# A change to a kernel

A Trainium2 kernel in Tile. Each change is traced through the code before it is run; then its result is given, and at the end why.

## The inputs

From the reference program:

~~~python
D_MODEL = 1024
BATCH = 1
SEQ = 512
DEPTH = 1
CTX_LEN = 256
GRID_W = 64
D_MIX = D_MODEL
D_CONV = D_MIX // 2
D_RWKV = D_MIX - D_CONV
RWKV_HEAD = 64
RWKV_HEADS = D_RWKV // RWKV_HEAD
W_LORA = 64
A_LORA = 64
G_LORA = 128
N_DIR = 2
D_FF = ((8 * D_MODEL // 3 + 127) // 128) * 128
PROJ = 3 * D_CONV + 3 * D_RWKV + W_LORA + A_LORA + G_LORA
RMS_EPS = 1e-6
GN_EPS = 64e-5
DECAY_SCALE = math.exp(-0.5)
MIX_WIDTH = D_MODEL
HG_HEADS = 4
HG_DK = 128
HG_DV = 128
HG_KEY_WIDTH = HG_HEADS * HG_DK
HG_VAL_WIDTH = HG_HEADS * HG_DV
HG_CHUNK = 64
ATT_HEADS = 8
ATT_KV_HEADS = 2
ATT_GROUP = ATT_HEADS // ATT_KV_HEADS
ATT_HD = 64
ATT_Q_WIDTH = ATT_HEADS * ATT_HD
ATT_KV_WIDTH = ATT_KV_HEADS * ATT_HD
WINDOW = 128
ATT_BLOCK = 128
HG_COLS = 2 * HG_KEY_WIDTH + 2 * HG_VAL_WIDTH
ATT_COLS = ATT_Q_WIDTH + 2 * ATT_KV_WIDTH
IN_COLS = HG_COLS + ATT_COLS
D_FF_2 = 2816
CONV_W = 3
EPS = 1e-6
_drawn_inputs = setup_inputs
def setup_inputs(seed=0):
    out = dict(first_inputs(seed))
    for name, value in second_inputs(seed + 1).items():
        if name != "x":
            out[name + "_2"] = value
    return out
def setup_inputs(seed=0):
    import zlib
    import numpy as np
    out = dict(_drawn_inputs(seed))
    spreads = {}
    factors = {'ctx': 3.706,
     'c_ctx': 8.0,
     'rw_w_up': 3.573,
     'rw_k_k': 8.0,
     'rw_k_a': 5.677,
     'rw_ln_g': 3.886,
     'rw_ln_b': 8.0,
     'ffn_conv_b': 8.0,
     'b_attn_2': 3.978,
     'hg_norm_w_2': 5.973,
     'sinks_2': 8.0,
     'norm_ffn_w_2': 3.902,
     'conv_b_2': 5.795,
     'final_norm_w_2': 2.865}
    for name, (base, spread) in spreads.items():
        noise = np.random.default_rng([zlib.crc32(name.encode()), seed]).standard_normal(out[name].shape)
        drawn = base * np.exp(spread * noise) if base else spread * noise
        out[name] = __import__('jax').numpy.asarray(drawn.astype(out[name].dtype))
    for name, factor in factors.items():
        out[name] = (out[name] * factor).astype(out[name].dtype)
    return out
~~~

## The kernel

This version passes the check below. Parts that the changes do not touch are left out, as marked.

~~~python
# ... lines 1 to 5 stand in the diff
from concourse import mybir
F32 = mybir.dt.float32
F32R = mybir.dt.float32r
I32 = mybir.dt.int32
AF = mybir.ActivationFunctionType
ALU = mybir.AluOpType
AX = mybir.AxisListType
PSUM = bass.MemoryType.PSUM
P = 128
NX = 512
NC_ = 256
NT = NX + NC_
KD = 8
FF = 22
CDEC = math.exp(-0.5)
VEC = {}
# ... lines 22 to 36 left out
def lay(I):
# ... lines 38 to 40 left out
    def chan(a):
        a = np.asarray(a).reshape(-1, a.shape[-1])
        r, n = a.shape
# ... lines 44 to 76 left out
    o["whi"] = np.ascontiguousarray(g["w_in_2"][0][:, 1024:1536].reshape(4, 2, P, 512).transpose(0, 2, 1, 3))
# ... lines 78 to 97 left out
    tri = np.zeros((P, 8, P), f)
    ss, tt = np.arange(P)[:, None], np.arange(P)[None, :]
    for l in range(7):
        m = 64 >> l
        tri[:, l] = (ss // (2 * m) == tt // (2 * m)) & (ss % (2 * m) < m) & (tt % (2 * m) >= m)
    tri[:, 7] = ss == tt
# ... lines 104 to 110 stand in the diff
        if self.dbg_ is not None:
            self.dbg_(name, ap)
    def v(self, name, i=0, n=1):
        o, _ = VEC[name]
        return self.vec[:, o + i:o + i + n]
# ... lines 116 to 118 left out
    def wsplit(self, ap, kc, n, sub=None):
        nc = self.nc
        sub = sub or kc
        his, los = [], []
        for i in range(0, kc, sub):
            m = min(sub, kc - i)
            w = self.wp.tile([P, m, n], F32, tag="w", name="w", bufs=self.wbufs)
            nc.sync.dma_start(out=w, in_=ap[:, i:i + m, :])
            hi = self.wp.tile([P, m, n], F32R, tag="whi", name="whi", bufs=self.wsbufs)
            lo = self.wp.tile([P, m, n], F32R, tag="wlo", name="wlo", bufs=self.wsbufs)
            self.split(hi, lo, w)
            his.append(hi)
            los.append(lo)
        return lambda k: (his[k // sub][:, k % sub, :], los[k // sub][:, k % sub, :])
    def mm3(self, out, terms, first=True, last=True):
        nc = self.nc
        n = len(terms)
        for i, (lh, ll, rh, rl) in enumerate(terms):
            nc.tensor.matmul(out, lh, rh, start=(first and i == 0), stop=False)
            nc.tensor.matmul(out, lh, rl, start=False, stop=False)
            nc.tensor.matmul(out, ll, rh, start=False, stop=(last and i == n - 1))
    def psax(self, n=512, name="px"):
        return self.ps.tile([P, n], F32, tag="ax", name=name, bufs=self.axbufs)
    def psmm(self, n=512, name="pm"):
        return self.ps.tile([P, n], F32, tag="mm", name=name, bufs=self.mmbufs)
    def split(self, hi, lo, src):
        self.nc.scalar.activation(out=hi, in_=src, func=AF.Copy)
        self.nc.vector.tensor_tensor(out=lo, in0=src, in1=hi.bitcast(F32), op=ALU.subtract)
    def rsqrt_bc(self, acc, T, inv_n, eps, pool, tag="rs"):
        nc = self.nc
        nj = T // P
# ... lines 150 to 153 left out
        nc.vector.tensor_scalar(out=m, in0=s, scalar1=inv_n, scalar2=eps, op0=ALU.mult, op1=ALU.add)
        r = pool.tile([P, nj], F32, tag=tag + "r", name="nr", bufs=2)
        nc.gpsimd.tensor_tensor(out=r, in0=m, in1=self.mhalf[:, 0:nj], op=ALU.pow)
        d = pool.tile([P, nj, P], F32, tag=tag + "d", name="nd", bufs=1)
        nc.vector.tensor_tensor(out=d, in0=self.c("ident").unsqueeze(1).to_broadcast([P, nj, P]), in1=r.unsqueeze(2).to_broadcast([P, nj, P]), op=ALU.mult)
# ... lines 159 to 172 stand in the diff
            yield
        nc.scalar.activation(out=row, in_=pm, func=AF.Copy)
        pt = ps.tile([P, P], F32, tag=pstag, name="adat", bufs=psbufs)
        nc.tensor.transpose(pt, row, self.c("ident"))
        ab = self.v("ada_b", 4 * q, 4)
        nc.vector.tensor_tensor(out=self.mod[:, 4 * q:4 * q + 4, :], in0=pt.rearrange("p (j i) -> p j i", i=32)[:, :, 0:2], in1=ab.unsqueeze(2).to_broadcast([P, 4, 2]), op=ALU.add)
    def pool(self, es, name, **k):
        return es.enter_context(self.tc.tile_pool(name=name, bufs=1, reuse_waits="tile", **k))
    def psum(self, es, name, side="left"):
        return self.pool(es, name, space=PSUM, side=side)
    def build(self):
        tc = self.tc
        with ExitStack() as es:
            self.dr = es.enter_context(tc.tile_pool(name="dr", bufs=1, space=bass.MemoryType.DRAM))
            p0 = self.p0 = self.pool(es, "p0", side="left")
# ... lines 188 to 194 left out
            with ExitStack() as er:
                r0 = self.r0 = self.pool(er, "r0", side="left")
                self.vt = r0.tile([P, 6, 512], F32, name="vt")
                self.lin = [r0.tile([P, NT], F32R, name=f"lin{i}") for i in range(2)]
                self.sg = r0.tile([P, NX], F32, name="sg")
                self.rD, self.kD, self.kkD = [[self.dr.tile([P, n], F32, name=f"{t}D{j}") for j in range(4)] for t, n in (("r", NX), ("k", NT), ("kk", NT))]
                st = lambda p, name, shape: p.tile([P] + shape, F32, name=name)
                KB = [st(r0, f"KB0{d}", [12, 2, 64]) for d in range(2)]
                KR = [st(r0, f"KR0{d}", [1280]) for d in range(2)]
                XT0, XT1 = self.XT0, _ = st(r0, "XT0", [24, 64]), zxb[:, 5:8, :].rearrange("p a (b c) -> p (a b) c", c=64)
                self.sets = [{"KB": KB, "KR": KR, "XT": (XT0, XT1, XT0, None)[j]} for j in range(4)]
                hc = [r0.tile([P, 6, NC_], F32R, tag=f"KB1{d}", name="hc", bufs=1) for d in range(2)]
                hc.append(r0.tile([P, 5, NC_], F32R, tag="KR10", name="hc", bufs=1))
                hc = [t[:, i, :] for t in hc for i in range(t.shape[1])]
                self.hc = [hc[:KD], hc[KD:2 * KD]]
                self.hb, self.kah, self.rkh = st(r0, "hb", [16]), st(r0, "kah", [2, 4]), st(r0, "rkh", [4, 2])
# ... lines 211 to 226 left out
    def sets1(self):
        r0 = self.r0
        KB = [r0.tile([P, 12, 2, 64], F32, tag=f"KB1{d}", name=f"KB1{d}", bufs=1) for d in range(2)]
        KR = [r0.tile([P, 1280], F32, tag=f"KR1{d}", name=f"KR1{d}", bufs=1) for d in range(2)]
        for j in (1, 3):
            self.sets[j].update(KB=KB, KR=KR)
    def t3(self, name, tag):
        return self.pp.tile([P, 780], F32, tag=tag, name=name, bufs=1)[:, 0:NT]
    def proj(self):
        nc, A, r1, p0 = self.nc, self.A, self.r1, self.p0
# ... lines 237 to 239 left out
        cc = self.pp.tile([P, KD, 2], F32, tag="bo", name="cc", bufs=2)
        nc.sync.dma_start(out=cc, in_=A["cc"])
        for k in range(KD):
            e = nc.scalar if k % 2 else nc.sync
            e.dma_start(out=xT[1][k], in_=A["cT"][:, k, :])
            e.dma_start(out=xT[0][k], in_=A["xT"][:, k, :])
        nc.scalar.dma_start(out=self.cst[:, 0:na], in_=A["cst"][:, 0:na])
        nc.scalar.dma_start(out=self.vec, in_=A["vec"])
        nc.scalar.dma_start(out=self.cst[:, na:], in_=A["cst"][:, na:])
        nc.gpsimd.memset(self.mhalf, -0.5)
        nc.gpsimd.memset(self.scz, 0.0)
        th = self.pp.tile([P, KD, 2], F32, tag="bo", name="th", bufs=2)
        nc.scalar.activation(out=th, in_=cc, func=AF.Tanh, scale=0.5)
        nc.vector.tensor_scalar(out=th, in0=th, scalar1=0.5, scalar2=0.5, op0=ALU.mult, op1=ALU.add)
        nc.vector.tensor_tensor(out=self.scz[:, :, 0:2], in0=th, in1=cc, op=ALU.mult)
        ht = [f"h{t}{k}" for k in range(KD) for t in ("hi", "lo")]
        slots = [r1.tile([P, 1, 512], F32, tag=t, name="adaw", bufs=1) for t in ht]
        k4 = lambda t: [t[:, i * 512:(i + 1) * 512].unsqueeze(1) for i in range(t.shape[1] // 512)]
        slots += [self.vt[:, i:i + 1, :] for i in range(6)]
        slots += k4(self.XT0.rearrange("p a b -> p (a b)")) + k4(self.sets[0]["KR"][0]) + k4(self.sets[0]["KR"][1])
# ... lines 260 to 266 stand in the diff
        for kc in range(KD):
            sq = self.t3("sq", "cs" if kc % 2 else "ta") if kc else acc
            for i in range(2):
                nc.scalar.activation(out=sq[:, C[i]], in_=xT[i][kc], func=AF.Square)
            if kc:
                nc.vector.tensor_tensor(out=acc, in0=acc, in1=sq, op=ALU.add)
        bcc, _ = self.rsqrt_bc(acc[:, 0:NC_], NC_, 1.0 / 1024, 1e-6, self.pp)
        bcx, _ = self.rsqrt_bc(acc[:, NC_:NT], NX, 1.0 / 1024, 1e-6, self.pp)
        for kc in range(KD):
            for i, bc in enumerate((bcx, bcc)):
                nc.vector.tensor_tensor(out=xT[i][kc], in0=xT[i][kc], in1=bc, op=ALU.mult)
        hhi = [[None] * KD, self.hc[0]]
        hlo = [[None] * KD, self.hc[1]]
        G = self.pp.tile([P, KD, 2], F32, tag="bo", name="G", bufs=2)
        for kc in range(KD):
            if kc % 4 == 0:
                ks = slice(kc, kc + 4)
                nc.vector.scalar_tensor_tensor(out=G[:, ks], in0=self.mod[:, 8 + kc:12 + kc], scalar=1.0, in1=self.v("norm1", kc, 4).unsqueeze(2).to_broadcast([P, 4, 2]), op0=ALU.add, op1=ALU.mult)
            hhi[0][kc], hlo[0][kc] = (r1.tile([P, NX], F32R, tag=f"h{t}{kc}", name="h" + t, bufs=1) for t in ("hi", "lo"))
            for i in range(2):
                g, sh = G[:, kc, i:i + 1], self.mod[:, kc, i:i + 1]
                nc.scalar.activation(out=hhi[i][kc], in_=xT[i][kc], func=AF.Identity, scale=g, bias=sh)
                nc.vector.tensor_scalar(out=xT[i][kc], in0=xT[i][kc], scalar1=g, scalar2=sh, op0=ALU.mult, op1=ALU.add)
                nc.vector.tensor_tensor(out=hlo[i][kc], in0=xT[i][kc], in1=hhi[i][kc].bitcast(F32), op=ALU.subtract)
        for t in (self.BK, self.AKD, *(t["XT"] for t in self.sets[:2])):
            nc.gpsimd.memset(t, 0.0)
        def tile_of(u, x=True, c=True):
            w = self.wsplit(A["win"][u], KD, P, 4)
            out = []
            for on, i, n in ((x, 0, NX), (c, 1, NC_)):
                if on:
                    pm = self.psmm(n)
                    self.mm3(pm, [(*w(k), hhi[i][k], hlo[i][k]) for k in range(KD)])
                    out.append(pm)
            return out
        px, pc = tile_of(24)
# ... lines 303 to 348 left out
        for j in range(4):
            px, = tile_of(12 + j, c=False)
            step()
            rt = self.zx[j]
# ... lines 353 to 356 left out
        for _ in self.prep(0):
            pass
        pv = [self.psmm() for _ in range(4)] + [self.psax() for _ in range(2)]
        for i in range(4):
            w = self.wsplit(A["wv"][i], 2, 512, 1)
            for tb in range(6):
                g, t0 = (1, tb * P) if tb < 2 else (0, tb * P - NC_)
                self.mm3(pv[tb], [(hhi[g][2 * i + a][:, t0:t0 + P], hlo[g][2 * i + a][:, t0:t0 + P], *w(a)) for a in range(2)], i == 0, i == 3)
        for tb in range(6):
            nc.scalar.activation(out=self.vt[:, tb, :], in_=pv[tb], func=AF.Copy)
        self.sets1()
        self.todo = self.prep(1)
# ... lines 369 to 372 left out
        for j in range(4):
            t = self.zx[j]
            pcc, = tile_of(4 + j, c=False)
            nc.scalar.activation(out=t, in_=pcc, func=AF.Copy)
# ... lines 377 to 381 left out
            nc.scalar.activation(out=t, in_=u[:, 0:NX], func=AF.Copy, scale=self.v("conva", j))
            for i in (1, 2):
                nc.vector.scalar_tensor_tensor(out=t, in0=u[:, i:i + NX], scalar=self.v("conva", 4 * i + j), in1=t, op0=ALU.mult, op1=ALU.add)
# ... lines 385 to 388 left out
            for _ in range(self.RC):
                next(self.todo, None)
    def consts(self):
# ... lines 392 to 394 left out
        nc.vector.tensor_scalar(out=self.kah[:, 1, :], in0=self.v("ka", 0, 4), scalar1=-0.5, scalar2=1.0, op0=ALU.mult, op1=ALU.add)
        nc.vector.tensor_tensor(out=self.rkh, in0=self.v("rk", 0, 4).unsqueeze(2).to_broadcast([P, 4, 2]), in1=self.c("hind").unsqueeze(1).to_broadcast([P, 4, 2]), op=ALU.mult)
    def rwkv(self, es, ep):
        nc, r2 = self.nc, self.r2
        st = lambda name, shape: r2.tile([P] + shape, F32, name=name)
# ... lines 400 to 405 left out
            nc.gpsimd.memset(t, 0.0)
        todo = self.todo
        for j in range(4):
            if j == 3:
                ep.close()
# ... lines 411 to 417 stand in the diff
                break
            self.chain(j, self.S[j], todo)
            nxt = self.prep(j + 2) if j < 2 else iter(())
            for _ in todo:
                pass
# ... lines 423 to 432 stand in the diff
        S = self.S[j] = dict(ST, PC=[])
        psm = lambda n, name: self.psp.tile([P, n], F32, tag="mm", name=name, bufs=1)
        t3r = lambda name, n=780: pp.tile([P, 780], F32, tag=name, name=name, bufs=1)[:, 0:n]
        kt = pp.tile([P, NT], F32, tag="kt", name="kt", bufs=1)
        kk = pp.tile([P, NT], F32, tag="kk", name="kk", bufs=1)
        rt = pp.tile([P, NX], F32, tag="rt", name="rt", bufs=1)
        nc.sync.dma_start(out=kt, in_=self.kD[j])
        nc.sync.dma_start(out=kk, in_=self.kkD[j])
        nc.sync.dma_start(out=rt, in_=self.rD[j])
        lw = pp.tile([P, 4, P], F32, tag="lw", name="lw", bufs=1)
        nc.sync.dma_start(out=lw, in_=self.A["lora"][:, j])
        lh = pp.tile([P, 4, P], F32R, tag="lh", name="lh", bufs=1)
        nc.scalar.activation(out=lh, in_=lw, func=AF.Copy)
        ll = pp.tile([P, 4, P], F32R, tag="ll", name="ll", bufs=1)
        nc.vector.tensor_tensor(out=ll, in0=lw, in1=lh.bitcast(F32), op=ALU.subtract)
        rk = pp.tile([P, 780], F32, tag="b1", name="rk", bufs=1)[:, 0:NX]
        nc.gpsimd.tensor_tensor(out=rk, in0=rt, in1=kt[:, NC_:NT], op=ALU.mult)
# ... lines 450 to 456 stand in the diff
        AKO = S["AKO"] = pp.tile([P, 24, 32], F32, tag="AKO", name="AKO", bufs=2)
        for d in range(2):
            def lora(i, out, bias):
                for a, b in ((0, NC_), (NC_, NT)):
                    pm = psm(b - a, "pl")
                    nc.tensor.matmul(pm, lh[:, 2 * i + d, :], self.lin[i][:, a:b], start=True, stop=False)
                    nc.tensor.matmul(pm, ll[:, 2 * i + d, :], self.lin[i][:, a:b], start=False, stop=True)
                    nc.scalar.activation(out=out[:, a // 64:b // 64, :], in_=ch(pm), func=AF.Tanh, scale=0.5, bias=bias)
            yield
# ... lines 466 to 472 left out
            yield
            cs = t3r("cs")
            if d == 0:
                nc.vector.tensor_tensor_scan(cs, self.c("scan"), sg, 0.0, ALU.mult, ALU.add)
            else:
                nc.vector.tensor_tensor_scan(cs[:, ::-1], self.c("scan"), sg[:, ::-1], 0.0, ALU.mult, ALU.add)
            c65 = cs.rearrange("p (c t) -> p c t", t=65)
            pi = sg[:, 0:NT]
# ... lines 481 to 487 stand in the diff
            yield
            ta = t3r("ta", NT)
            lora(1, ch(ta), self.hb[:, 8 + 4 * d + j:8 + 4 * d + j + 1])
            kb, kr = ST["KB"][d], ST["KR"][d]
            ks, bs = d, 1 - d
            yield
            b1 = t3r("b1", NT)
            nc.vector.scalar_tensor_tensor(out=b1, in0=ta, scalar=1.0, in1=kk, op0=ALU.add, op1=ALU.mult)
            nc.vector.scalar_tensor_tensor(out=kb[:, :, bs, :], in0=ch(b1), scalar=0.5, in1=ch(pi), op0=ALU.mult, op1=ALU.mult)
            nc.scalar.activation(out=ta, in_=ta, func=AF.Identity, scale=self.kah[:, 0, j:j + 1], bias=self.kah[:, 1, j:j + 1])
            nc.vector.tensor_tensor(out=b1, in0=ta, in1=kt, op=ALU.mult)
            nc.vector.tensor_tensor(out=kb[:, :, ks, :], in0=ch(b1), in1=ch(pi), op=ALU.mult)
            yield
# ... lines 501 to 504 left out
            nc.vector.tensor_tensor(out=krx[:, :, 1, :], in0=ch(rt), in1=inc[:, 4:12, :], op=ALU.mult)
            yield
# ... lines 507 to 514 left out
            for q in range(3):
                yield
# ... lines 517 to 520 left out
                pv = pa.rearrange("p (a t) -> p a t", t=64)
                u = slice(8 * q, 8 * q + 8)
                nc.scalar.activation(out=self.AKD[o:o + 32, u, :], in_=pv[o:o + 32, :, 0:32], func=AF.Copy)
                nc.scalar.activation(out=self.AKD[o + 32:o + 64, u, :], in_=pv[o + 32:o + 64, :, 32:64], func=AF.Copy)
# ... lines 525 to 529 left out
    def inverse(self, j):
        nc, pp = self.nc, self.pp
# ... lines 532 to 537 left out
        for k in range(31):
            if k % 4 == 0:
                yield
# ... lines 541 to 547 left out
        yield
        N = 24
        for o, F in ((64, F1), (0, F2)):
            for q in range(2):
                r = slice(o + 32 * q, o + 32 * q + 32)
                nc.scalar.activation(out=XT[r, 0:N, 32 * q:32 * q + 32], in_=F[r, 0:N, :], func=AF.Copy)
        T = big("T")
        b0, b1 = [slice(o, o + 32) for o in (0, 64)], [slice(o + 32, o + 64) for o in (0, 64)]
        yield
        ps = lambda name: self.psp.tile([P, 16, 32], F32, tag="inv", name=name, bufs=1)
        for p0, p1 in ((0, 16), (16, N)):
            pt = ps("pt")
# ... lines 560 to 562 left out
            for i in range(2):
                nc.scalar.activation(out=T[b1[i], p0:p1, :], in_=pt[b1[i], 0:p1 - p0, :], func=AF.Copy)
        yield
        for p0, p1 in ((0, 16), (16, N)):
            pt = ps("po")
            for p in range(p0, p1):
                nc.tensor.matmul(pt[b1[0], p - p0, :], F1[b1[0], p, :], T[b1[0], p, :], start=True, stop=True)
                nc.tensor.matmul(pt[b0[1], p - p0, :], T[b1[1], p, :], F1[b1[1], p, :], start=True, stop=True)
            nc.scalar.activation(out=XT[b1[0], p0:p1, 0:32], in_=pt[b1[0], 0:p1 - p0, :], func=AF.Copy, scale=-1.0)
# ... lines 572 to 579 stand in the diff
        Y = [r2.tile([P, 4, P], F32, tag=f"Y{d}", name="Y", bufs=2) for d in range(2)]
        chunk = lambda d, g: g if d == 0 else (3 - g if g < 4 else 15 - g)
        cells = {}
        def pair(i, d):
            c0 = min(chunk(d, 2 * i), chunk(d, 2 * i + 1))
            x = c0 >= 4
            W = P if x else 64
            kr, kb = S["KR"][d], S["KB"][d]
            bk, A = self.BKR[d][i % 2], self.AS[d][i % 2]
            o = 256 + (c0 - 4) * P if x else c0 * 64
            src = kr[:, o:o + 2 * W].rearrange("p (c t) -> p c t", c=2)
            ps = self.ps2.tile([P, 2, 2, W], F32, tag="sc", name="psc", bufs=2)
            for h in range(2):
                r = slice(64 * h, 64 * h + 64)
                nc.sync.dma_start(out=bk[r, :, h, 0:W], in_=src[r])
            for c in range(2):
                rhs = bk[:, c, :, 0:W]
                nc.tensor.matmul(ps[:, c], kb[:, c0 + c].rearrange("p a t -> p (a t)"), rhs, start=True, stop=True)
            m = self.c(f"m{d}").bitcast(I32)[:, 0:W]
            nc.vector.copy_predicated(A[:, :, :, 0:W].rearrange("p c h t -> p (c h) t"), m.unsqueeze(1).to_broadcast([P, 4, W]), ps.rearrange("p c h t -> p (c h) t"))
# ... lines 600 to 603 left out
            nc.scalar.activation(out=kt, in_=pt, func=AF.Copy)
            for c in range(2):
                cells[d, c0 + c] = (A[:, c], kt[:, c, :], kr[:, o + c * W:o + c * W + W], W)
        for g in range(12):
# ... lines 608 to 610 left out
            for d in range(2):
                c = chunk(d, g)
                A, KBt, KR, W = cells.pop((d, c))
                x = W == P
                vr, ur = slice(64 * d, 64 * d + 64), slice(64 - 64 * d, 128 - 64 * d)
                VU = self.VU[d][g % 3]
                nc.gpsimd.tensor_copy(out=VU[vr], in_=self.vt[64 * (c % 2):64 * (c % 2) + 64, c // 2, j * P:(j + 1) * P])
                p1 = self.ps2.tile([P, P], F32, tag=f"c1{d}", name="p1", bufs=1)
                S0 = self.S0[d]
                if g:
                    nc.tensor.matmul(p1[0:W], KR, S0, start=True, stop=False)
                for h in range(2):
                    hs = slice(64 * h, 64 * h + 64)
                    nc.tensor.matmul(p1[0:64, hs], A[:, h, 0:64], VU[:, hs], start=(g == 0), stop=(g == 0 or h == 1))
                R = self.R[d][g % 2]
                nc.scalar.activation(out=R[64 - 64 * d:128 - 64 * d], in_=p1[0:64], func=AF.Copy)
                p2 = self.ps2.tile([P, P], F32, tag=f"c2{d}", name="p2", bufs=1)
                for h in range(2):
                    hs = slice(64 * h, 64 * h + 64)
                    nc.tensor.matmul(p2[ur, hs], XT[:, 2 * c + h, :], R[:, hs], start=True, stop=True)
                nc.scalar.activation(out=VU[ur], in_=p2[ur], func=AF.Copy, scale=-1.0)
                if g < 11:
# ... lines 633 to 636 left out
                    for h in range(2):
                        hs = slice(64 * h, 64 * h + 64)
                        nc.scalar.activation(out=S0[hs, hs], in_=p3[hs, hs], func=AF.Copy, scale=S["PC"][d][hs, c:c + 1])
                if x:
                    for h in range(2):
                        hs = slice(64 * h, 64 * h + 64)
# ... lines 643 to 649 stand in the diff
        nc, r2 = self.nc, self.r2
        t2 = lambda name: r2.tile([P, 4, 2, 64], F32, tag="g2", name=name, bufs=3)
        sm = lambda name: r2.tile([P, 4, 2], F32, tag="gs", name=name, bufs=4)
        ys = t2("ys")
        nc.gpsimd.tensor_tensor(out=ys.rearrange("p n h v -> p n (h v)"), in0=Y[0], in1=Y[1], op=ALU.add)
# ... lines 655 to 657 left out
        nc.vector.tensor_reduce(out=m, in_=ys, axis=AX.X, op=ALU.add)
# ... lines 659 to 664 left out
        nc.vector.tensor_reduce(out=v, in_=sq, axis=AX.X, op=ALU.add)
        nc.vector.tensor_scalar(out=v, in0=v, scalar1=1.0 / 64, scalar2=64e-5, op0=ALU.mult, op1=ALU.add)
# ... lines 667 to 670 left out
        nc.gpsimd.tensor_tensor(out=bv, in0=self.vt[:, 2:6, j * P:(j + 1) * P].rearrange("p n (h v) -> p n h v", h=2), in1=bo.unsqueeze(3).to_broadcast([P, 4, 2, 64]), op=ALU.mult)
        z = self.zx[4 + j]
        py = self.ps2.tile([P, 4, P], F32, tag="sc", name="py", bufs=2)
        for i in range(4):
            nc.tensor.transpose(py[:, i, :], yc[:, i].rearrange("p h v -> p (h v)"), self.c("ident"))
        nc.scalar.activation(out=z, in_=py.rearrange("p a b -> p (a b)"), func=AF.Identity, scale=self.v("lng", j), bias=self.v("lnb", j))
        pv = self.ps2.tile([P, 4, P], F32, tag="sc", name="pv", bufs=2)
        for i in range(4):
            nc.tensor.transpose(pv[:, i, :], bv[:, i].rearrange("p h v -> p (h v)"), self.c("ident"))
        nc.vector.tensor_tensor(out=z, in0=pv.rearrange("p a b -> p (a b)"), in1=z, op=ALU.add)
        pg = self.ps2.tile([P, NX], F32, tag="sc", name="pg", bufs=2)
        gup = r2.tile([P, P], F32, tag="gup", name="gup", bufs=1)
        nc.sync.dma_start(out=gup, in_=self.A["gup"][j])
# ... lines 684 to 687 left out
    def tail(self):
        nc, A = self.nc, self.A
        with ExitStack() as es:
            ea = es.enter_context(ExitStack())
            pa = self.pool(ea, "pmix", side="right")
            self.ahi = [pa.tile([P, NX], F32R, name=f"ahi{i}") for i in range(8)]
            self.alo = [pa.tile([P, NX], F32R, name=f"alo{i}") for i in range(8)]
            self.bc = self.wp.tile([P, NX], F32, name="bc")
            self.rt = self.wp.tile([P, 4], F32, name="rt")
# ... lines 697 to 735 left out
    def sumsq(self, acc, x, scale=1.0):
# ... lines 737 to 746 left out
    def out_proj1(self):
        nc = self.nc
        g1, sh = self.mod[:, 16:24, 0], self.mod[:, 24:32, 0]
        G = self.q.tile([P, KD], F32, name="G2")
# ... lines 751 to 762 left out
        H = NX // 2
        for hf in range(2):
# ... lines 765 to 772 left out
            bc, _ = self.rsqrt_bc(acc, H, 1.0 / 1024, 1e-6, self.q)
# ... lines 774 to 808 left out
    def ffn_up1(self):
        nc, u = self.nc, self.A["fup"]
        pms = self.linear_halves([u[0], u[FF], u[1], u[FF + 1]])
        for j in range(FF):
# ... lines 813 to 816 left out
            pv = pms.pop(0) if pms else self.linear(u[FF + j])
            nc.vector.tensor_tensor(out=acc, in0=pv, in1=acc, op=ALU.mult)
            self.split(self.hid[j][0], self.hid[j][1], acc)
    def ffn_up2(self):
        nc = self.nc
        for j in range(FF):
# ... lines 823 to 828 left out
            pv = self.linear(self.A["wu2"][j])
# ... lines 830 to 833 left out
    def out_proj2(self, act):
# ... lines 835 to 843 left out
        bc, _ = self.rsqrt_bc(acc, NX, 1.0 / 1024, 1e-6, self.q)
        nc.scalar.activation(out=self.bc, in_=bc, func=AF.Copy)
    def ffn_down1(self):
# ... lines 847 to 867 left out
        m1, r1, m2, r2 = sm("m1"), sm("r1"), sm("m2"), self.rt
        nc.vector.tensor_scalar(out=m1, in0=s[:, 0:4], scalar1=1.0 / 1024, scalar2=1e-6, op0=ALU.mult, op1=ALU.add)
# ... lines 870 to 872 left out
        nc.vector.tensor_scalar(out=m2, in0=m2, scalar1=1.0 / 1024, scalar2=1e-6, op0=ALU.mult, op1=ALU.add)
# ... lines 874 to 876 left out
        for r in (r2, r1):
# ... lines 878 to 881 left out
            bcs.append(bc)
        nc.scalar.activation(out=self.bc, in_=bcs[0], func=AF.Copy)
# ... lines 884 to 886 left out
    def mixer2(self):
        nc, q, A = self.nc, self.q, self.A
        t512 = lambda name: q.tile([P, NX], F32, name=name)
        tri = q.tile([P, 8, P], F32, name="tri")
        nc.scalar.dma_start(out=tri, in_=A["tri"])
        sinks = q.tile([P, 8], F32, name="sinks")
        nc.scalar.dma_start(out=sinks, in_=A["sinks"])
# ... lines 894 to 896 left out
        e0, e1 = q.tile([P, 4], F32, name="e0"), q.tile([P, 4], F32, name="e1")
        for e, l in ((e0, l0), (e1, l1)):
            nc.vector.tensor_tensor(out=e, in0=l, in1=lm, op=ALU.subtract)
            nc.scalar.activation(out=e, in_=e, func=AF.Exp)
        nc.vector.tensor_tensor(out=e1, in0=e0, in1=e1, op=ALU.add)
# ... lines 902 to 910 stand in the diff
        scaled = lambda u, t: nc.vector.tensor_tensor(out=t, in0=self.linear(win[u]), in1=self.bc, op=ALU.mult)
# ... lines 912 to 921 stand in the diff
            nc.scalar.activation(out=sh[h], in_=sh[h], func=AF.Ln)
            bb = t512(f"b{h}")
# ... lines 924 to 939 stand in the diff
        avt = q.tile([P, 4, P], F32, name="avt")
        def unit_q(h):
            pm = self.linear(win[h])
            nc.vector.scalar_tensor_tensor(out=qg[h], in0=pm, scalar=128.0 ** -0.5, in1=self.bc, op0=ALU.mult, op1=ALU.mult)
        def unit_s(h):
            scaled(12 + h, sh[h])
            t = q.tile([P, NX], F32, tag="th", name="th", bufs=1)
            nc.scalar.activation(out=t, in_=sh[h], func=AF.Tanh, scale=0.5)
            nc.vector.scalar_tensor_tensor(out=sh[h], in0=t, scalar=1.0, in1=sh[h], op0=ALU.add, op1=ALU.mult)
        def unit_a(u, t, i):
            scaled(u, t)
            nc.scalar.activation(out=t, in_=t, func=AF.Identity, bias=self.v("battn", i))
        def unit_k():
            ak = q.tile([P, NX], F32, tag="th", name="ak", bufs=1)
            unit_a(20, ak, 4)
            for g in range(2):
                nc.gpsimd.memset(kz[g], 0.0)
                for e in range(2):
                    nc.gpsimd.tensor_copy(out=kz[g][64 * e:64 * e + 64, e, P:], in_=ak[64 * g:64 * g + 64, :])
        def unit_v():
            av = q.tile([P, NX], F32, tag="th", name="av", bufs=1)
            unit_a(21, av, 5)
            pt = self.ps.tile([P, NX], F32, tag="at", name="avt", bufs=2)
# ... lines 963 to 979 stand in the diff
            self.split(self.ahi[4 + k], self.alo[4 + k], aq[k])
    def hgrn(self, h, qg, kg, b, vt, sh, tri, hgh):
        nc, q = self.nc, self.q
        st = q.tile([P, 4, P], F32, tag="st", name="st", bufs=2)
        nc.gpsimd.memset(st, 0.0)
        tmp = lambda name, tag, n=2: q.tile([P, NX], F32, tag=tag, name=name, bufs=n)
        for l in range(8):
            yield
            if l < 7:
# ... lines 989 to 1000 left out
                nc.vector.tensor_tensor(out=kv[:, :, 0, :], in0=dv[:, :, 0, :], in1=v4(kg)[:, :, 0, :], op=ALU.mult)
                nc.vector.tensor_tensor(out=kv[:, :, 1, :], in0=dv[:, :, 1, :], in1=v4(qg)[:, :, 1, :], op=ALU.mult)
                l_, r_ = qk, qk
            else:
                l_, r_ = kg, qg
            pm = self.ps.tile([P, 4, P], F32, tag="hs", name="hs", bufs=2)
            for c in range(4):
                nc.tensor.matmul(pm[:, c, :], l_[:, c * P:(c + 1) * P], r_[:, c * P:(c + 1) * P], start=True, stop=True)
            nc.vector.copy_predicated(st, tri.bitcast(I32)[:, l:l + 1, :].to_broadcast([P, 4, P]), pm)
        yield
# ... lines 1011 to 1013 left out
        nc.vector.tensor_tensor(out=qe, in0=qg, in1=eb, op=ALU.mult)
# ... lines 1015 to 1020 left out
        nc.vector.tensor_tensor(out=kh, in0=kh, in1=kg, op=ALU.mult)
        pk = self.ps.tile([P, NX], F32, tag="ho", name="pk", bufs=1)
# ... lines 1023 to 1025 left out
        nc.scalar.activation(out=kt, in_=pk, func=AF.Copy)
        yield
        po = self.ps.tile([P, 4, P], F32, tag="po", name="po", bufs=1)
        S = None
        for c in range(4):
            vv = vt[:, c, h * P:(h + 1) * P]
            nc.tensor.matmul(po[:, c, :], st[:, c, :], vv, start=True, stop=(c == 0))
            if c:
                nc.tensor.matmul(po[:, c, :], qe[:, c * P:(c + 1) * P], S, start=False, stop=True)
            if c < 3:
                ps = self.ps.tile([P, P], F32, tag="ho", name="sn", bufs=1)
                nc.tensor.matmul(ps, kt[:, c * P:(c + 1) * P], vv, start=True, stop=True)
                Sn = q.tile([P, P], F32, tag="S", name="S", bufs=3)
                if c:
                    nc.vector.scalar_tensor_tensor(out=Sn, in0=S, scalar=bl[:, c:c + 1], in1=ps, op0=ALU.mult, op1=ALU.add)
                else:
                    nc.scalar.activation(out=Sn, in_=ps, func=AF.Copy)
                S = Sn
        sq = tmp("hsq", "df")
        nc.scalar.activation(out=sq, in_=po.rearrange("p c v -> p (c v)"), func=AF.Square)
        ss = q.tile([P, 4], F32, tag="hss", name="hss", bufs=2)
        nc.vector.tensor_reduce(out=ss, in_=sq.rearrange("p (c v) -> p c v", v=P), axis=AX.X, op=ALU.add)
        nc.vector.tensor_scalar(out=ss, in0=ss, scalar1=1.0 / P, scalar2=1e-6, op0=ALU.mult, op1=ALU.add)
        r = q.tile([P, 4], F32, tag="hr", name="hr", bufs=2)
        nc.gpsimd.tensor_tensor(out=r, in0=ss, in1=self.mhalf[:, 0:4], op=ALU.pow)
        o = q.tile([P, 4, P], F32, tag="ho", name="ho", bufs=2)
        nc.vector.tensor_tensor(out=o, in0=po, in1=r.unsqueeze(2).to_broadcast([P, 4, P]), op=ALU.mult)
        yield
        pt = self.ps.tile([P, NX], F32, tag="ho", name="hot", bufs=1)
# ... lines 1055 to 1065 stand in the diff
            nc.tensor.matmul(ps, aq[:, n * P:(n + 1) * P], kz[:, :, n * P + K0:n * P + 256], start=True, stop=True)
            s = q.tile([P, 2, W], F32, tag="as", name="as", bufs=2)
            mask = self.c("att")[:, K0:256].unsqueeze(1).to_broadcast([P, 2, W])
            nc.vector.scalar_tensor_tensor(out=s, in0=ps, scalar=0.125, in1=mask, op0=ALU.mult, op1=ALU.add)
            sm = lambda name: q.tile([P, 2], F32, tag=name, name=name, bufs=3)
            m, nm, den, es = sm("am"), sm("anm"), sm("aden"), sm("aes")
            nc.vector.tensor_reduce(out=m, in_=s, axis=AX.X, op=ALU.max)
            sk = sinks[:, 2 * j:2 * j + 2]
            nc.vector.tensor_tensor(out=m, in0=m, in1=sk, op=ALU.max)
            nc.vector.tensor_scalar(out=nm, in0=m, scalar1=-1.0, scalar2=None, op0=ALU.mult)
            nc.vector.tensor_tensor(out=es, in0=sk, in1=m, op=ALU.subtract)
            nc.scalar.activation(out=es, in_=es, func=AF.Exp)
            for e in range(2):
                nc.scalar.activation(out=s[:, e, :], in_=s[:, e, :], func=AF.Exp, bias=nm[:, e:e + 1], accum_out=den[:, e:e + 1])
            nc.vector.tensor_tensor(out=den, in0=den, in1=es, op=ALU.add)
# ... lines 1081 to 1099 stand in the diff
        y0, fnw, out = free[0:4], free[4:6], free[8:16]
        for i in range(2):
            nc.scalar.dma_start(out=fnw[i], in_=A["fnw"][:, i * NX:i * NX + NX])
        ss = q.tile([P, 2, 4], F32, name="ss")
        for c in range(2):
# ... lines 1105 to 1108 left out
            for k0 in range(0, FF, 2):
                w = self.wsplit(A["wd2"][c, k0:k0 + 2].rearrange("k p n -> p k n"), 2, NX)
                for t in range(4):
                    ts = slice(t * P, (t + 1) * P)
                    self.mm3(pms[t], [(hid[k0 + a][0][:, ts], hid[k0 + a][1][:, ts], *w(a)) for a in range(2)], False, k0 == FF - 2)
            for t in range(4):
# ... lines 1115 to 1120 left out
                nc.vector.tensor_tensor(out=m, in0=ss[:, 0, t:t + 1], in1=ss[:, 1, t:t + 1], op=ALU.add)
                nc.vector.tensor_scalar(out=m, in0=m, scalar1=1.0 / 1024, scalar2=1e-6, op0=ALU.mult, op1=ALU.add)
                r = q.tile([P, 1], F32, tag="fr", name="fr", bufs=4)
                nc.gpsimd.tensor_tensor(out=r, in0=m, in1=self.mhalf[:, 0:1], op=ALU.pow)
                for i, y in enumerate((y0[t], pms[t])):
                    o = out[2 * t + i]
                    nc.vector.scalar_tensor_tensor(out=o, in0=y, scalar=r, in1=fnw[i], op0=ALU.mult, op1=ALU.mult)
                    nc.sync.dma_start(out=A["out"][t * P:(t + 1) * P, i * NX:i * NX + NX], in_=o)
def kernel(**inputs):
    import concourse.bacc as bacc
    from concourse.bass_utils import run_bass_kernel_spmd
    arrays = lay(inputs)
    nc = bacc.Bacc("TRN2", target_bir_lowering=False, num_devices=1)
    A = {n: nc.dram_tensor("in_" + n, a.shape, F32, kind="ExternalInput").ap() for n, a in arrays.items()}
    A["out"] = nc.dram_tensor("out", (NX, 1024), F32, kind="ExternalOutput").ap()
# ... lines 1136 to 1139 left out
~~~

## The check

Each version is built for the chip and then run in the instruction-level simulator with its race detector on. The run must end, and the outputs must be finite and agree with the reference within bounds. A version can fail by a data race, a semaphore race, a deadlock, NaN or inf, wrong values, a read of memory that it has not written, or a refusal by the build. The simulator fills memory that was never written with NaN and refuses most reads of bytes that still belong to an earlier tile. Tile gives a tile its slot at its first write; tiles of one tag take their slots in the order in which the code first writes them, while other ready work may be reordered; a deadlock over slots is found when the kernel is built. The race detector takes semaphore waits and drains, with what follows from them, as order. Queue order serves between TensorE's matmuls and transposes, except in the row-tile case below; on another engine it does not order a compute instruction's write after an earlier compute instruction's read, whatever the distance. It also counts as data races, when nothing orders them, two engines on one PSUM bank and 32-partition quadrant, reads included; two matmuls from different row tiles of one tiling mode into one bank and quadrant; and two Pool instructions in which different Q7 cores both read or both write the same 16 partitions, the cores being counted from each operand's start partition. A wait on an engine's compute instruction covers its earlier compute instructions. Most reads of SBUF or PSUM bytes last written under another tensor's name are refused, padding included.

## Change 1, to the kernel above

~~~diff
--- before.py
+++ after.py
@@ -1,5 +1,6 @@
 import math
 from contextlib import ExitStack
+from itertools import chain
 import numpy as np
 import concourse.bass as bass
 import concourse.tile as tile
@@ -104,7 +105,10 @@
     o["tri"] = tri
     return o
 class K:
-    RA, RB, RC = 6, 4, 5
+    MU = [i / 18 for i in range(18)]
+    MH = [(2.5 + i * 0.37) / 18 for i in range(45)]
+    MT = [(11.6 + i * 0.23) / 18 for i in range(32)]
+    RA, RB, RC, RD = 6, 4, 5, 2
     def __init__(self, tc, A, dbg=None, stop=99):
         self.tc, self.nc, self.A, self.dbg_, self.stop = tc, tc.nc, A, dbg, stop
     def dbg(self, name, ap):
@@ -159,14 +163,19 @@
         bc = self.psax(T, "nbc")
         nc.tensor.matmul(bc, self.c("ones"), d.rearrange("p a b -> p (a b)"), start=True, stop=True)
         return bc, r
+    def ada_load(self, q, tiles):
+        kc = 0
+        for w in tiles:
+            n = w.shape[1]
+            self.nc.sync.dma_start(out=w, in_=self.A["adaw"][q, :, kc:kc + n, :])
+            kc += n
+        return tiles
     def ada(self, q, tiles, row, ps, pstag, psbufs):
         nc = self.nc
         pm = ps.tile([P, P], F32, tag=pstag, name="adap", bufs=psbufs)
         kc = 0
         for w in tiles:
-            n = w.shape[1]
-            nc.sync.dma_start(out=w, in_=self.A["adaw"][q, :, kc:kc + n, :])
-            for i in range(n):
+            for i in range(w.shape[1]):
                 for j in range(4):
                     nc.tensor.matmul(pm[32 * j:32 * j + 32, :], self.scz[:, kc, :], w[:, i, j * P:(j + 1) * P], start=(kc == 0), stop=(kc == KD - 1))
                 kc += 1
@@ -260,7 +269,7 @@
         slots += [self.wp.tile([P, 1, 512], F32, tag="w", name="adaw", bufs=self.wbufs) for _ in range(32 - len(slots))]
         for i, q in enumerate((2, 0, 3, 1)):
             row = self.t3("adar", "b1")[:, 0:P]
-            for _ in self.ada(q, slots[8 * i:8 * i + 8], row, self.ps, "mm", self.mmbufs):
+            for _ in self.ada(q, self.ada_load(q, slots[8 * i:8 * i + 8]), row, self.ps, "mm", self.mmbufs):
                 pass
         C = (slice(NC_, NT), slice(0, NC_))
         acc = self.t3("acc", "sg")
@@ -411,7 +420,7 @@
                 self.wp = self.pool(es, "wp", side="right")
                 self.mmbufs, self.axbufs, self.wbufs, self.wsbufs = 6, 2, 3, 4
                 with ExitStack() as ea:
-                    todo = self.ada12(self.psum(ea, "psa", side="right"))
+                    todo = self.ada12(4, 12, self.psum(ea, "psa", side="right"), "ad", 2)
                     self.chain(j, self.S[j], todo)
                     for _ in todo:
                         pass
@@ -423,10 +432,20 @@
             for _ in range(self.RA):
                 next(nxt, None)
             todo = nxt
-    def ada12(self, ps):
-        for q in range(4, 12):
-            row = self.wp.tile([P, P], F32, tag="ar", name="adar", bufs=1)
-            yield from self.ada(q, [self.wp.tile([P, 2, 512], F32, tag="w", name="adaw", bufs=self.wbufs) for _ in range(4)], row, ps, "ad", 2)
+    def ada12(self, q0, q1, ps, tag, bufs):
+        tags, n = [("w", self.wbufs), ("whi", self.wsbufs), ("wlo", self.wsbufs)], 0
+        nxt = []
+        for q in range(q0, q1 + 1):
+            now, nxt = nxt, []
+            if q < q1:
+                for _ in range(4):
+                    t, b = tags[n % 3]
+                    n += 1
+                    nxt.append(self.wp.tile([P, 2, 512], F32, tag=t, name="adaw", bufs=b))
+                self.ada_load(q, nxt)
+            if now:
+                row = self.wp.tile([P, P], F32, tag="ar", name="adar", bufs=1)
+                yield from self.ada(q - 1, now, row, ps, tag, bufs)
     def prep(self, j):
         nc, pp = self.nc, self.pp
         ST = self.sets[j]
@@ -450,7 +469,7 @@
         pb = psm(8, "pb")
         for i in range(4):
             nc.tensor.matmul(pb[:, 2 * i:2 * i + 2], rk[:, i * P:(i + 1) * P], self.rkh[:, j, :], start=True, stop=True)
-        bo = pp.tile([P, 4, 2], F32, tag="bo4", name="bo", bufs=4)
+        bo = self.r0.tile([P, 4, 2], F32, tag="bo4", name="bo", bufs=4)
         nc.scalar.activation(out=bo.rearrange("p a b -> p (a b)"), in_=pb, func=AF.Copy)
         S["bo"] = bo
         ch = lambda t: t.rearrange("p (c t) -> p c t", t=64)
@@ -481,7 +500,7 @@
             nc.scalar.activation(out=ch(pi), in_=c65[:, :, lo:lo + 64], func=AF.Exp, scale=0.5 * CDEC)
             nc.scalar.activation(out=cs, in_=cs, func=AF.Exp, scale=-0.5 * CDEC)
             inc, exc = c65[:, :, lo:lo + 64], c65[:, :, d:d + 64]
-            pc = pp.tile([P, 12], F32, tag="pc", name="pc", bufs=8)
+            pc = self.r0.tile([P, 12], F32, tag="pc", name="pc", bufs=8)
             e = 64 * lo
             nc.gpsimd.tensor_copy(out=pc.unsqueeze(2), in_=c65[:, :, e:e + 1])
             S["PC"].append(pc)
@@ -572,8 +591,6 @@
             nc.scalar.activation(out=XT[b0[1], p0:p1, 32:64], in_=pt[b0[1], 0:p1 - p0, :], func=AF.Copy, scale=-1.0)
         if j == 1:
             self.dbg("XT", XT)
-    def rate(self, g):
-        return self.RB
     def chain(self, j, S, todo):
         nc, r2 = self.nc, self.r2
         XT = S["XT"]
@@ -643,7 +660,7 @@
                         nc.tensor.matmul(p1[64:128, hs], A[:, h, 64:128], VU[:, hs], start=False, stop=(h == 1))
                     cx = c - 4
                     nc.scalar.activation(out=Y[d][64 * (cx % 2):64 * (cx % 2) + 64, cx // 2, :], in_=p1[64:128], func=AF.Copy)
-            for _ in range(self.rate(g)):
+            for _ in range(self.RB if j < 3 else self.RD):
                 next(todo, None)
         self.gn(j, Y, S["bo"])
     def gn(self, j, Y, bo):
@@ -902,9 +919,11 @@
         nc.vector.reciprocal(out=e1, in_=e1)
         hgh = q.tile([P, 1], F32, name="hgh")
         nc.vector.tensor_scalar(out=hgh, in0=self.v("hgn"), scalar1=0.5, scalar2=None, op0=ALU.mult)
-        lb, oml = q.tile([P, 4], F32, name="lb"), q.tile([P, 4], F32, name="oml")
-        nc.vector.tensor_tensor(out=lb, in0=e0, in1=e1, op=ALU.mult)
-        nc.vector.tensor_scalar(out=oml, in0=lb, scalar1=-1.0, scalar2=1.0, op0=ALU.mult, op1=ALU.add)
+        hlb, hom, nom = (q.tile([P, 4], F32, name=n) for n in ("hlb", "hom", "nom"))
+        nc.vector.tensor_tensor(out=hlb, in0=e0, in1=e1, op=ALU.mult)
+        nc.vector.tensor_scalar(out=hom, in0=hlb, scalar1=-0.5, scalar2=0.5, op0=ALU.mult, op1=ALU.add)
+        nc.vector.tensor_scalar(out=nom, in0=hom, scalar1=-1.0, scalar2=None, op0=ALU.mult)
+        nc.vector.tensor_scalar(out=hlb, in0=hlb, scalar1=0.5, scalar2=0.5, op0=ALU.mult, op1=ALU.add)
         win = A["win2"]
         kg, b = [], []
         sh = [t512(f"sh{h}") for h in range(4)]
@@ -912,10 +931,10 @@
         for h in range(4):
             f = sh[h]
             scaled(4 + h, f)
-            nc.scalar.activation(out=f, in_=f, func=AF.Sigmoid)
-            nc.vector.tensor_scalar(out=f, in0=f, scalar1=oml[:, h:h + 1], scalar2=lb[:, h:h + 1], op0=ALU.mult, op1=ALU.add)
+            nc.scalar.activation(out=f, in_=f, func=AF.Tanh, scale=0.5)
             k = t512(f"kg{h}")
-            nc.vector.tensor_scalar(out=k, in0=f, scalar1=-1.0, scalar2=1.0, op0=ALU.mult, op1=ALU.add)
+            nc.vector.tensor_scalar(out=k, in0=f, scalar1=nom[:, h:h + 1], scalar2=hom[:, h:h + 1], op0=ALU.mult, op1=ALU.add)
+            nc.vector.tensor_scalar(out=f, in0=f, scalar1=hom[:, h:h + 1], scalar2=hlb[:, h:h + 1], op0=ALU.mult, op1=ALU.add)
             nc.vector.tensor_scalar(out=f, in0=f, scalar1=2.0 ** -64, scalar2=None, op0=ALU.max)
             kg.append(k)
         for h in range(4):
@@ -924,16 +943,7 @@
             for c in range(4):
                 nc.vector.tensor_tensor_scan(bb[:, c * P:(c + 1) * P], self.c("ones"), sh[h][:, c * P:(c + 1) * P], 0.0, ALU.mult, ALU.add)
             b.append(bb)
-        tags = [("mm", 2), ("mm", 2), ("hs", 2), ("hs", 2)]
-        pv = [self.ps.tile([P, NX], F32, tag=t, name="pv", bufs=n) for t, n in tags]
-        for i in range(4):
-            w = self.wsplit(A["whi"][i], 2, NX)
-            for tb in range(4):
-                t0 = tb * P
-                self.mm3(pv[tb], [(self.ahi[2 * i + a][:, t0:t0 + P], self.alo[2 * i + a][:, t0:t0 + P], *w(a)) for a in range(2)], i == 0, i == 3)
         vt = q.tile([P, 4, NX], F32, name="vt2")
-        for tb in range(4):
-            nc.scalar.activation(out=vt[:, tb, :], in_=pv[tb], func=AF.Copy, scale=self.rt[:, tb:tb + 1])
         qg = [t512(f"qg{h}") for h in range(4)]
         aq = [t512(f"aq{j}") for j in range(4)]
         kz = [q.tile([P, 2, P + NX], F32, name=f"kz{g}") for g in range(2)]
@@ -963,17 +973,33 @@
             for i in range(4):
                 nc.tensor.transpose(pt[:, i * P:(i + 1) * P], av[:, i * P:(i + 1) * P], self.c("ident"))
             nc.scalar.activation(out=avt.rearrange("p a b -> p (a b)"), in_=pt, func=AF.Copy)
-        hg = lambda h: self.hgrn(h, qg[h], kg[h], b[h], vt, sh[h], tri, hgh)
-        at = lambda j: self.attn(j, aq[j], kz[j // 2], avt, sinks)
-        unit_q(0)
-        units = [lambda: unit_q(1), lambda: unit_s(0), lambda: unit_q(2), lambda: unit_s(1), lambda: unit_k(), lambda: unit_v(),
-                 lambda: unit_a(16, aq[0], 0), lambda: unit_q(3), lambda: unit_a(17, aq[1], 1), lambda: unit_s(2), lambda: unit_s(3),
-                 lambda: unit_a(18, aq[2], 2), lambda: unit_a(19, aq[3], 3)]
-        for i, g in enumerate((hg(0), hg(1), at(0), hg(2), at(1), hg(3), at(2), at(3))):
-            for s, _ in enumerate(g):
-                if s % 2 == 0 and units:
-                    units.pop(0)()
-        assert not units
+        def units_v2():
+            pv = [self.ps.tile([P, NX], F32, tag=t, name="pv", bufs=2) for t in ("mm", "mm", "at", "at")]
+            for i in range(4):
+                w = self.wsplit(A["whi"][i], 2, NX)
+                for tb in range(4):
+                    t0 = tb * P
+                    self.mm3(pv[tb], [(self.ahi[2 * i + a][:, t0:t0 + P], self.alo[2 * i + a][:, t0:t0 + P], *w(a)) for a in range(2)], i == 0, i == 3)
+                yield
+            for tb in range(4):
+                nc.scalar.activation(out=vt[:, tb, :], in_=pv[tb], func=AF.Copy, scale=self.rt[:, tb:tb + 1])
+        def units():
+            unit_q(0)
+            yield
+            yield from units_v2()
+            for f, *a in ((unit_q, 1), (unit_s, 0), (unit_k,), (unit_v,), (unit_q, 2), (unit_s, 1), (unit_a, 16, aq[0], 0),
+                          (unit_a, 17, aq[1], 1), (unit_q, 3), (unit_s, 2), (unit_a, 18, aq[2], 2), (unit_a, 19, aq[3], 3), (unit_s, 3)):
+                f(*a)
+                yield
+        H = chain(*(self.hgrn(h, qg[h], kg[h], b[h], vt, sh[h], tri, hgh) for h in range(4)))
+        T = self.attn(aq, kz, avt, sinks)
+        todo = sorted([(x, 0) for x in self.MU] + [(x, 1) for x in self.MH] + [(x, 2) for x in self.MT])
+        G = (units(), H, T)
+        for _, i in todo:
+            next(G[i], None)
+        for g in G:
+            for _ in g:
+                pass
         self.dbg("z1", sh[1])
         for k in range(4):
             self.split(self.ahi[k], self.alo[k], sh[k])
@@ -1055,11 +1081,10 @@
         for c in range(4):
             nc.tensor.transpose(pt[:, c * P:(c + 1) * P], o[:, c, :], self.c("ident"))
         nc.vector.scalar_tensor_tensor(out=sh, in0=pt, scalar=hgh, in1=sh, op0=ALU.mult, op1=ALU.mult)
-    def attn(self, j, aq, kz, avt, sinks):
+    def attn(self, aqs, kzs, avt, sinks):
         nc, q = self.nc, self.q
-        g = j // 2
-        for n in range(4):
-            yield
+        def front(j, n):
+            aq, kz = aqs[j], kzs[j // 2]
             K0 = P if n == 0 else 0
             W = 256 - K0
             ps = self.ps.tile([P, 2, W], F32, tag="at", name="as", bufs=2)
@@ -1081,19 +1106,31 @@
             nc.vector.reciprocal(out=den, in_=den)
             for e in range(2):
                 nc.vector.tensor_scalar(out=s[:, e, :], in0=s[:, e, :], scalar1=den[:, e:e + 1], scalar2=None, op0=ALU.mult)
-            nb = W // P
+            return s, W // P
+        def back(j, n, s, nb):
+            g = j // 2
             pt = self.ps.tile([P, 2 * nb, P], F32, tag="at", name="apt", bufs=2)
             for e in range(2):
                 for i in range(nb):
                     nc.tensor.transpose(pt[:, e * nb + i, :], s[:, e, i * P:(i + 1) * P], self.c("ident"))
-            pT = q.tile([P, 2 * nb, P], F32, tag="apT", name="apT", bufs=3)
+            pT = q.tile([P, 2 * nb, P], F32, tag="apT", name="apT", bufs=2)
             nc.scalar.activation(out=pT, in_=pt, func=AF.Copy)
             po = self.ps.tile([P, P], F32, tag="at", name="ao", bufs=2)
             for e in range(2):
                 for i in range(nb):
                     kb = n - nb + 1 + i
                     nc.tensor.matmul(po[64 * e:64 * e + 64, :], avt[:, kb, 64 * g:64 * g + 64], pT[:, e * nb + i, :], start=(i == 0), stop=(i == nb - 1))
-            nc.scalar.activation(out=aq[:, n * P:(n + 1) * P], in_=po, func=AF.Copy)
+            nc.scalar.activation(out=aqs[j][:, n * P:(n + 1) * P], in_=po, func=AF.Copy)
+        last = None
+        for j in range(4):
+            for n in range(4):
+                now = (j, n, *front(j, n))
+                yield
+                if last:
+                    back(*last)
+                    yield
+                last = now
+        back(*last)
     def ffn_down2(self):
         nc, q, A, hid = self.nc, self.q, self.A, self.hid
         free = [self.p2.tile([P, NX], F32, tag=f"a{t}{i}", name="free", bufs=1) for t in "hl" for i in range(8)]
~~~

### Trace

1. The hunks, in order.
 - Import `chain`. New class lists `MU`, `MH`, `MT` and constant `RD`.
 - New `ada_load`; `ada` loses its DMA. `proj` calls `self.ada_load(q, slots[8*i:8*i+8])`.
 - `ada12` takes `q0, q1, ps, tag, bufs`, prefetches one q ahead, and spreads tiles over tags `w`, `whi`, `wlo`.
 - `bo` (4 slots) and `pc` (8 slots) move from `pp` to `r0`.
 - `rate` goes; the trip count is `self.RB if j < 3 else self.RD`.
 - `mixer2`: `lb`/`oml` become `hlb`/`hom`/`nom`, and Sigmoid becomes Tanh.
 - The v projection moves into `units_v2`, PSUM tags mm, mm, at, at. Generators are merged by time.
 - `attn` is one generator with `front`/`back`; `apT` goes from 3 slots to 2.

2. Names. The global `chain` is used bare in `mixer2`; the method is reached only as `self.chain`, so neither hides the other. The class comprehensions use only literals and `range`. `ada12(4, 12, psa, "ad", 2)` matches its signature. The only printed call of `rate` is replaced.

3. `proj` ada. Slots: 16 `h` tiles, 6 from `vt`, 3 from `XT0` (24*64 = 1536), 2+2 from `KR` (1280 // 512 = 2 each), 29 in all, so 3 tiles of tag `w`. The last group, slots 24 to 31, contains all three. Previously each was loaded just before its matmuls; now all 8 are loaded before the first matmul of the group. Can three `w` tiles be live? Only if `wbufs` is at least 3 at this point. That assignment is in the left-out lines; the printed one, at j == 3, is 3. This stays open as a small risk. The coverage holds: eight tiles of n = 1 give kc 0..7, and `w.shape[1]` is 1.

4. `ada12`, by hand. q=4: `now` is empty, tiles 0..3 loaded (w, whi, wlo, w). q=5: tiles 4..7 loaded (whi, wlo, w, whi), then `ada(4)` on 0..3. Live `w`: 0, 3, 6, three of three slots. Live `whi`: 1, 4, 7, three of four. Live `wlo`: 2, 5. q=6: tiles 8..11 after ada(4)'s reads; `w` 9 takes the slot of 0, `whi` 10 the fourth slot, `wlo` 8 and 11 the third and fourth. Any eight consecutive indices hold at most three of one residue, so no load waits for a matmul later in code order. q=12: nothing loaded, `ada(11)` runs. All eight q from 4 to 11 are done, each with kc 0..7 over four [P,2,512] tiles. Does a load waiting on the sync queue block `chain`'s `bk` DMAs in a cycle? Its release depends only on matmuls earlier in code, whose own loads are ahead of it. No cycle. The slots are 2*512*4 = 4096 bytes, the same as the `whi`/`wlo` tiles of 2x512 in `wsplit`, so the tags do not grow from those.

5. Pace at j == 3. `RD` = 2 over 12 groups gives 24 `next` calls; the rest of the yields go in `for _ in todo: pass` before `psa` closes. The mod columns are all written.

6. `bo` and `pc`. `ep.close()` happens at j == 3, while `gn` reads `S["bo"]` and `chain` reads `S["PC"]` afterwards. In `r0`, which `er` holds open, the tiles live on. Four preps make 4 `bo` and 8 `pc`, exactly the slot counts, so no slot is reused early. Growth of `r0` is about 0.5 KiB, with the same amount leaving `pp`.

7. Gate algebra. sigmoid(x) = 0.5 + 0.5*t, t = tanh(x/2). f = (1-lb)*sig + lb = 0.5(1-lb)t + 0.5(1+lb). `hom` = -0.5*lb + 0.5, `nom` = -hom, then `hlb` = 0.5*lb + 0.5, overwritten after `hom` has read it. f = hom*t + hlb matches. k = 1-f = hom - hom*t = `nom`*t + `hom` matches, and `k` reads f before f is overwritten. The Trainium skill's ScalarE page gives tanh a generation budget of 4 ULP against 40 for sigmoid, so precision does not get worse there. Where t nears -1, f nears lb with an absolute error near fp32 rounding; the clamp at 2^-64 remains before the Ln.

8. Counting `next` calls. Units: `unit_q(0)`, four v2 trips, then 13 units (the vt copies run at the head of the sixth call): 18 calls, at times 0..17 (in eighteenths). hgrn: 8 + 3 printed yields per head, 44 in all, so 45 calls at 2.5 + 0.37(c-1). Attention: 16 front yields + 15 back yields, so 32 calls at 11.6 + 0.23(t-1). All three match the lists, and the drain loop covers any difference.

9. Are hgrn's inputs written before they are read in code order? Head h has its l-bodies starting at calls 2, 13, 24, 35, and its final `sh` step at 12, 23, 34, 45.
 - `qg`: written at 0, 5, 9, 13; read first at 2.87, 6.94, 11.01, 15.08.
 - `vt`: written at 5; `po` of head 0 is call 11, at 6.2.
 - `sh`: `unit_s` at 6, 10, 14, 17; final steps at 6.57, 10.64, 14.71, 18.78.
 Every write precedes. The tightest is `sh[0]`, by 0.57. Its earlier use as log gate ended in the scans above.

10. Attention. Front k (k ≥ 1) is call 2k, back k is call 2k+3. `unit_k` at 7 and `unit_v` at 8 precede 11.6. `aq[0]` at 11 < 11.6; `aq[1]` at 12, front(1,0) is call 8 at 13.21; `aq[2]` at 15, front(2,0) is call 16 at 15.05; `aq[3]` at 16, front(3,0) is call 24 at 16.89. The margin 0.05/18 is far above floating-point rounding, so the sort is right. `back(j,n)` overwrites columns n of `aq[j]` after front(j,n) has read them; front(j,n+1) reads other columns.

11. Attention slots. `s` has 2 slots: front k+1 is written, then back k reads s(k), then front k+2 takes its slot. At most two are live. `am`, `anm`, `aden`, `aes` die within `front`. `apT` is written and read within one `back`, so 2 slots suffice. PSUM `at`: the front tile is drained to `s` before the yield; `pt` and `po` in `back` make two.

12. PSUM during v2. `pv` holds both `mm` and both `at` banks from time 1 to 5. The other work in that span is hgrn from 2.5, using `hs`, `ho`, `po`: disjoint banks. No `linear` or attention call falls there; `unit_v` needs `at` at 8, after the copies at 5. The accumulation opens at i == 0 and closes at i == 3 with no foreign matmul in its bank, so no `start` clears its bits. Banks: mm 2 + hs 2 + ho 1 + po 1 + at 2 = 8.

13. Interleaving on `th`. `unit_s`, `ak`, `av` each finish with the single slot inside one unit. `ahi`/`alo` are overwritten by `split` only after all generators drain, so the later `linear` reads are safe. SBUF: one small [P,4] tile more, against 2 KiB (4*128*4) less from `apT`.

14. Weighing. No printed line gives a fault. The riskiest new access is front(2,0) reading `aq[2]` at 15.05, closed by `unit_a, 18, aq[2], 2` sorting at 15. The residue is the unseen `wbufs` in `proj` and unprinted yields in hgrn. The forecast is a pass.

Verdict before the run: it passes the check (chance of passing: 87 in 100).

### Result

The version passed the check.

## Why change 1 passed

A near version read memory that it had not written, or went out of bounds:

~~~text
RuntimeError: Attempt to read data for sbuf tensor aq2_9282 (id: 940) accessed memory that's potentially conflicting with
  - hh12_6492 (line 725, 
~~~

From that version to this one:

~~~diff
--- before.py
+++ after.py
@@ -108,5 +108,5 @@
     MU = [i / 18 for i in range(18)]
     MH = [(2.5 + i * 0.37) / 18 for i in range(45)]
-    MT = [(11.1 + i * 0.23) / 18 for i in range(32)]
+    MT = [(11.6 + i * 0.23) / 18 for i in range(32)]
     RA, RB, RC, RD = 6, 4, 5, 2
     def __init__(self, tc, A, dbg=None, stop=99):
~~~

The easiest place to break is the sort that merges three generators by hand-set times. In eighteenths, `units()` makes call 0 at 0 and writes `aq[2]` through `(unit_a, 18, aq[2], 2)` in its call at 15. `attn` runs `front(2, 0)` in its 16th call, so `MT = [(11.6 + i * 0.23) / 18 ...]` puts that read at 11.6 + 15 × 0.23 = 15.05. The write comes first in code by 0.05, and Tile then orders the pair.

The near version began at 11.1, which puts the same call at 14.55, before the write at 15. The message fits: a read of `aq2` met bytes still belonging to `hh12`, an earlier tile. The message does not print the reader; it is likely the matmul in `front` taking `aq[:, n * P:(n + 1) * P]`. At 11.1 the others still held: `aq[0]` 11 before 11.1, `aq[1]` 12 before 12.71, `aq[3]` 16 before 16.39. Only `aq[2]` was late, and it is the tile that the message names.

The deciding rule comes from the check's text and the message: most reads of bytes still owned by an earlier tile are refused, and this one was. Tile orders conflicting accesses in the order the code issues them, so it cannot repair a read issued before its write.

On a chip. No chip run of this version is shown, and a pass in the simulator leaves that open.

The trace in hindsight. The forecast was right. Step 10 decided it, with `aq[2]` at 15 and `front(2,0)` at 15.05, and step 14 named that access as the riskiest; the near version confirms it.

One detail of step 10 is false: "back k is call 2k+3" fails for k = 15. The last `back(*last)` has no yield before it other than that of back 14 in call 31, so it runs in call 32, not 33. Nothing depends on it, and step 8's 32 calls are right.

Step 3 rested on the unseen `wbufs` in `proj`; the pass settles that the build found no deadlock there. The hgrn count rested on printed yields with lines left out; the pass settles that no read there came too early.

To carry over. When generators are interleaved by hand-set times, work out for each shared tile the time of the call that first writes it and of the call that first reads it, for every head or index, since one offset can be right for three tiles and late for the fourth.
